# A change to a kernel

A Trainium2 kernel in raw Bass. Each change is traced through the code before it is run; then its result is given, and at the end why.

## The inputs

From the reference program:

~~~python
D_MODEL = 1024
BATCH = 1
SEQ = 512
DEPTH = 2
CTX_LEN = 256
GRID_W = 64
EPS = 1e-6
FOURIER_GROUPS = 4
FOURIER_GD = 64
FOURIER_W = FOURIER_GROUPS * FOURIER_GD
ATT_HEADS = 8
ATT_KV_HEADS = 2
ATT_GROUP = ATT_HEADS // ATT_KV_HEADS
HEAD_DIM = 64
ATT_W = ATT_HEADS * HEAD_DIM
ATT_KV_W = ATT_KV_HEADS * HEAD_DIM
HG_HEADS = 4
HG_DK = 64
HG_DV = 64
HG_W = HG_HEADS * HG_DK
MIX_W = FOURIER_W + ATT_W + HG_W
OFF_FOURIER = 0
OFF_Q = OFF_FOURIER + FOURIER_W
OFF_K = OFF_Q + ATT_W
OFF_V = OFF_K + ATT_KV_W
OFF_FF = OFF_V + ATT_KV_W
OFF_FB = OFF_FF + HG_W
OFF_I = OFF_FB + HG_W
OFF_HQ = OFF_I + HG_W
OFF_G = OFF_HQ + HG_W
PROJ_W = OFF_G + HG_W
D_FF = -(-8 * D_MODEL // (3 * 256)) * 256
ROPE_THETA = 10000.0
Q_BLOCK = 128
HG_CHUNK = 64
N_EVEN = (DEPTH + 1) // 2
N_ODD = DEPTH // 2
D_FF_2 = 2816
NORM_EPS = 1e-6
ATTN_HEADS = 8
ATTN_WIDTH = ATTN_HEADS * HEAD_DIM
ROT_DIM = HEAD_DIM // 4
ROPE_THETA_2 = 500000.0
MOBA_BLOCK = 256
MOBA_TOPK = 3
MOBA_Q_CHUNK = 32
def setup_inputs(seed=0):
    out = dict(first_inputs(seed))
    for name, value in second_inputs(seed + 1).items():
        if name != "x":
            out[name + "_2"] = value
    return out
def setup_inputs(seed=0):
    import zlib
    import numpy as np
    out = dict(_drawn_inputs(seed))
    spreads = {}
    factors = {'q_norm': 8.0,
     'k_norm': 8.0,
     'hg_norm': 4.688,
     'lru_gate_a_b_2': 39.458,
     'lru_gate_x_b_2': 8.0}
    for name, (base, spread) in spreads.items():
        noise = np.random.default_rng([zlib.crc32(name.encode()), seed]).standard_normal(out[name].shape)
        drawn = base * np.exp(spread * noise) if base else spread * noise
        out[name] = __import__('jax').numpy.asarray(drawn.astype(out[name].dtype))
    for name, factor in factors.items():
        out[name] = (out[name] * factor).astype(out[name].dtype)
    return out
~~~

## The kernel

This version passes the check below. Parts that the changes do not touch are left out, as marked.

~~~python
import numpy as np
import concourse.bass as bass
from concourse import mybir
F32 = mybir.dt.float32
F32R = mybir.dt.float32r
U8 = mybir.dt.uint8
ALU = mybir.AluOpType
ACT = mybir.ActivationFunctionType
AX_X = mybir.AxisListType.X
P = 128
D = 1024
NC = D // P
SEQ, CTX = 512, 256
TOK = SEQ + CTX
BANK = 512
DEPTH = 2
HD = 64
DFF = 2816
GROUPS = [8, 8, 6]
PANEL = NC * 2 * P
EPS = 1e-6
MOD = 6 * NC
SH_A, SC_A, G_A, SH_F, SC_F, G_F = (NC * j for j in range(6))
UF, UQ, UK, UV, UFF, UFB, UI, UHQ, UG, UN = 0, 2, 6, 7, 8, 10, 12, 14, 16, 18
# ... lines 25 to 30 left out
    at, n = {}, 0
# ... lines 32 to 36 left out
        at[name] = n
# ... lines 38 to 41 left out
    at, n = {}, 0
# ... lines 43 to 54 left out
FIRST, N_PANELS = panel_starts()
# ... lines 56 to 62 left out
def entered_stages():
    return {FIRST[name] for l in range(DEPTH) for name in (f"a{l}.up0", f"in{l}", f"b{l}.up0")}
def wide_starts():
    return entered_stages() | {FIRST[f"out{l}"] for l in range(DEPTH)}
def late_starts():
    return [FIRST[name] for name in LATE]
def split_steps():
    at, n, wide = {}, 1, wide_starts()
    for i in range(N_PANELS):
        at[i] = []
        while n < N_PANELS and n <= i + (3 if i >= FOUR else 1) and len(at[i]) < 2:
            if earlier_of(n) is not None and earlier_of(n) >= i:
                break
            if n == FIRST["out0"] + 1:
# ... lines 77 to 79 left out
        if i == FIRST["out0"] - 1:
# ... lines 81 to 84 left out
    first = FIRST["out0"]
    at["mo"] += [n for n in at[first] if n == first + 2]
    at[first] = [n for n in at[first] if n != first + 2]
    for first in late_starts():
        own = range(first, first + 4)
        at["late", first] = [n for i in own for n in at[i] if n not in own]
# ... lines 91 to 96 stand in the diff
BEGUN = 6
SPLITS = split_steps()
ENTERED = entered_stages() | {0} | {FIRST[name] + p for name in ("ff0.up0", "wi1", "ff1.up0") for p in range(2)}
def place(m):
    return {4: 4, 5: 7, 6: 5}.get(m, m if m < 4 else (1, 0, 3, 2)[(m - 7) % 4])
# ... lines 102 to 107 left out
class Signal:
    def __init__(self, sem, by=1):
        self.sem, self.by, self.n, self.at, self.final = sem, by, 0, {}, False
    def up(self, instruction, *keys):
        instruction.then_inc(self.sem, self.by)
        self.n += self.by
        for key in keys:
            self.at[key] = self.n
    def mark(self, *keys):
        for key in keys:
            self.at[key] = self.n
    def __getitem__(self, key):
        if self.final:
            return self.sem, self.at[key]
        return self.sem, self.at.get(key, 1)
    def now(self):
        return self.sem, max(self.n, 1)
# ... lines 125 to 130 left out
def program(nc, xT, cvec, cols, panels, ada_panels, w_four, lru_gates, mats, rope1, rope2, dft_x, dft_c, masks,
            causal, head_mask, head_rows, out):
    def semaphore(name):
        return nc.semaphore(name).__enter__()
    block_summed = Signal(semaphore("block_summed"))
    matmul_done = Signal(semaphore("matmul_done"))
    panel_high = Signal(semaphore("panel_high"))
    panel_low = Signal(semaphore("panel_low"))
    scalar_wrote = Signal(semaphore("scalar_wrote"))
    vector_wrote = Signal(semaphore("vector_wrote"))
    gpsimd_wrote = Signal(semaphore("gpsimd_wrote"))
    panel_landed = [Signal(semaphore(f"panel_landed_{s}"), 16) for s in range(2)]
    start_landed = [Signal(semaphore(f"start_landed_{s}"), 16) for s in range(8)]
    ada_landed = [Signal(semaphore(f"ada_landed_{s}"), 16) for s in range(2)]
    next_ada_landed = [Signal(semaphore(f"next_ada_landed_{s}"), 16) for s in range(2)]
    const_landed = Signal(semaphore("const_landed"), 16)
# ... lines 147 to 158 stand in the diff
        def __init__(self, at):
            self.at = at
        def take(self, name, shape, dt=F32):
            t = nc.alloc_sbuf_tensor_at(name, shape, dt, offset=self.at)
            self.at += -(-int(np.prod(shape[1:])) * (1 if dt is U8 else 4) // 32) * 32
            assert self.at <= base + 219 * 1024 - 256, (name, self.at)
            return t
    keep = Shelf(base)
    X = keep.take("X", [P, NC, TOK])
    raw = keep.take("raw", [P, 2, PANEL])
    WH = [keep.take(f"WH{s}", [P, NC, 2 * P], F32R) for s in range(2)]
    WL = [keep.take(f"WL{s}", [P, NC, 2 * P], F32R) for s in range(2)]
# ... lines 171 to 176 stand in the diff
    for s in (2, 3):
        top = Shelf(base + 219 * 1024 - 256 - (4 - s) * 2 * 4 * PANEL)
        WH.append(top.take(f"WH{s}", [P, NC, 2 * P], F32R))
        WL.append(top.take(f"WL{s}", [P, NC, 2 * P], F32R))
    eps = keep.take("eps", [P, 1])
    one = keep.take("one", [P, 1])
    spare = keep.take("spare", [P, 1])
    RC = keep.take("RC", [P, TOK // P])
    cv = keep.take("cv", [P, NC, 32])
    HM = keep.take("HM", [P, 4])
    sh = keep.take("sh", [P, NC, 32])
    shb = keep.take("shb", [P, 4])
    PS = nc.psum_tensor("PS", [P, 8, BANK], F32).__enter__()
    ONES, EYE, BO, RQ, D0, D1, R0, R1, R2, DC, DS = (M[:, j, :] for j in range(11))
    first = -(-keep.at // 256) * 256
    shelf = Shelf(first)
    ring_start = [shelf.take(f"ada_start{s}", [P, NC, 2 * P]) for s in range(6)]
    mix1 = []
    for l in range(DEPTH):
        shelf = Shelf(first if l == 0 else base + 219 * 1024 - 256 - UN * TOK * 4)
        b = {"U": shelf.take(f"U_{l}", [P, UN, TOK])}
        top = shelf.at if l == 0 else first
        shelf = Shelf(top)
        b["XH"] = shelf.take(f"XHp_{l}", [P, NC, TOK], F32R)
        b["XL"] = shelf.take(f"XLp_{l}", [P, NC, TOK], F32R)
        b["ada"] = [shelf.take(f"ada_win{s}_{l}", [P, NC, 2 * P]) for s in range(2)]
        b["AD"] = [shelf.take(f"AD{s}_win_{l}", [P, 2 * P]) for s in range(2)]
        shelf = Shelf(top)
        b["tab"] = shelf.take(f"rope_{l}", [P, 2, TOK])
        b["KK"] = [shelf.take(f"KK{kv}_{l}", [P, TOK]) for kv in range(2)]
# ... lines 207 to 211 left out
        b["QN"] = [shelf.take(f"QN{s}_{l}", [P, TOK if l < DEPTH - 1 else SEQ]) for s in range(2)]
# ... lines 213 to 221 left out
        shelf = Shelf(loop)
        b |= attend_buffers(shelf, f"a{l}", TOK)
        b["at_ada"] = [shelf.take(f"ada_at{s}_{l}", [P, NC, 2 * P]) for s in range(2)]
        shelf = Shelf(top)
        for k in ("F", "QP"):
            b[k] = [shelf.take(f"{k}{d}_{l}", [P, 2, TOK]) for d in range(2)]
# ... lines 228 to 230 left out
        b["S"] = [shelf.take(f"S{d}_{l}", [P, NT, 2, HD]) for d in range(2)]
        b["MK"] = shelf.take(f"MK_{l}", [P, 2, LEVELS, HD], U8)
        b["tot"] = [{h: shelf.take(f"tot{d}{h}_{l}", [P, 2, TOK // h]) for h in (2 << i for i in range(LEVELS))}
                    for d in range(2)]
        b["lb"] = shelf.take(f"lb_{l}", [P, 2, 2])
        b["oml"] = shelf.take(f"oml_{l}", [P, 2, 2])
        shelf = Shelf(top)
        n = TOK if l < DEPTH - 1 else SEQ
# ... lines 239 to 244 stand in the diff
        shelf = Shelf(at)
        b = {k: shelf.take(f"{k}_{name}", [P, NC, n], F32R) for k in order}
        b["GA"] = shelf.take(f"GA_{name}", [P, n])
        return b
    ffn = {"ff0": ffn_buffers("ff0", first, TOK), "ff1": ffn_buffers("ff1", first, SEQ, ("HH", "HL", "XH", "XL"))}
    shelf = Shelf(first)
# ... lines 251 to 254 left out
    for l in range(DEPTH):
        for name in (f"a{l}", f"b{l}"):
            shelf = Shelf(second)
            b = {"Y": shelf.take(f"Y_{name}", [P, NC, SEQ])}
            for k in ("HH", "XH", "XL", "HL"):
                b[k] = shelf.take(f"{k}_{name}", [P, NC, SEQ], F32R)
# ... lines 261 to 263 left out
        low, high = Shelf(second), Shelf(second + 4 * tile)
# ... lines 265 to 268 left out
        lows = Shelf(second).take(f"XLr_{l}", [P, 2 * NC, SEQ], F32R)
        highs = Shelf(second + 4 * tile).take(f"XHr_{l}", [P, NC, SEQ], F32R)
# ... lines 271 to 274 left out
        else:
# ... lines 276 to 282 left out
            b["sp"] = high.take("sp_", [P, 4])
            b["sq"] = high.take("sq_", [P, 4])
            shelf = Shelf(base + 219 * 1024 - 256 - 4 * 4 * PANEL)
# ... lines 286 to 290 left out
    def emit(te, ac, ve, gp, sp):
        emptied = {}
        def bank(b, signal, *key):
            emptied[b] = (signal, key)
        def wait_bank(b):
            if b in emptied:
                signal, key = emptied[b]
                te.wait_ge(*signal[key])
        def fence(eng, stage, *but):
            for s in (B, T, A, V, G):
                value = s[("end", stage)]
                if value[1] > 0 and s not in but:
                    eng.wait_ge(*value)
# ... lines 304 to 307 left out
        def flat(a, n):
            return PS[:, a:a + 2, :].rearrange("p b n -> p (b n)")[:, 0:n]
        def sp_panels():
# ... lines 311 to 316 stand in the diff
                if n == 0:
# ... lines 318 to 328 stand in the diff
            if earlier_of(n) is not None:
                ac.wait_ge(*B[("panel", earlier_of(n))])
            H.up(ac.activation(WH[s].rearrange("p k n -> p (k n)"), raw[:, n % 2, :], ACT.Copy), n)
# ... lines 332 to 336 left out
        def te_gemm(name, n, nk, XH, XL, ctx, ready, evac, beside=None, start=0):
            p0 = FIRST[name]
            for p in range(start, n):
                s = slot_of(p0 + p)
                te.wait_ge(*L[p0 + p])
                for j in range(2):
# ... lines 343 to 348 left out
                    for k in range(nk):
                        if m == 0:
                            ready(k)
                        for q, (w, x) in enumerate(((WH, XH), (WH, XL), (WL, XH))):
# ... lines 353 to 382 left out
        def te_product(to, s, j, k, XH, XL, cols, last, first=0):
# ... lines 384 to 387 left out
        def te_wide(name, stage, n, XH, XL, evac, before, place, beside=None):
# ... lines 389 to 429 left out
        def te_late(name, nk, XH, XL, ready, evac, before, begun=0, lead=2):
            p0 = FIRST[name]
            def products(m, h, ks):
                first = first_k(m)
# ... lines 434 to 537 left out
        def ac_stats(name, ctx, summed, into=RS, part=5, bc=6, between=()):
            n = TOK if ctx else SEQ
            if summed:
                ac.wait_ge(*T[(name, "sum", NC - 1)])
# ... lines 542 to 553 left out
        def ve_normed(name, XH, XL, ctx, gain, shift, ahead=None, after=None):
            ve.wait_ge(*A[(name, "RS")])
            def scale(c):
                if ahead:
                    ahead(c)
                if c >= 2:
                    if not shift and c % 2:
                        ve.wait_ge(*G[(name, "XL", c - 2)])
# ... lines 562 to 591 left out
        def te_normed(name, shift):
            return lambda k: te.wait_ge(*(V if shift or k % 2 == 0 else G)[(name, "XL", k)])
# ... lines 594 to 608 left out
        def te_raw(name, run, XH, XL, ctx, norm_ctx, evac):
# ... lines 610 to 621 left out
            def bias_sum():
                te.wait_ge(*A[(name, "bias parts")])
# ... lines 624 to 627 left out
            def panel(p, at, ready, done):
# ... lines 629 to 659 left out
            panel(0, 0, lambda k: te.wait_ge(*V[(name, "raw", k)]), raw_done)
            panel(1, 4, te_normed(name, True), lambda k, t: None)
        def ac_enter1(name, run, XH, norm_ctx, shift):
            ac.wait_ge(*T[(name, "bias parts")])
# ... lines 664 to 690 left out
        def gp_ada(name, into, signal, panel, back=None):
# ... lines 692 to 694 left out
        def te_ada_parts(name, panel, ring, landed, m):
            te.wait_ge(*landed[(name, panel)])
            wait_bank(4 + m % 2)
            for k in range(NC):
                g = slice(k % 4 * 32, k % 4 * 32 + 32)
                t = te.matmul(PS[g, 4 + m % 2, 0:2 * P], cv[:, k, :], ring[:, k, :], start=k < 4, stop=k >= 4,
                              skip_group_check=True)
            T.up(t, (name, "parts", panel))
        def te_ada_sum(name, panel, AD, m, by):
            te.wait_ge(*by[(name, "parts", panel)])
# ... lines 705 to 710 left out
        def ac_ada_parts(name, panel, AD, m):
            ac.wait_ge(*T[(name, "parts", panel)])
# ... lines 713 to 716 left out
        def ve_ada_parts(name, panel, AD, m):
            ve.wait_ge(*T[(name, "parts", panel)])
# ... lines 719 to 721 left out
            V.up(ve.tensor_copy(AD[m % 2][:], PS[:, 4 + m % 2, 0:2 * P]), (name, "parts", panel))
        def ve_ada_bias(name, panel, m, n=2):
            ve.wait_ge(*T[(name, "ada", panel)])
            ve_ada_add(name, panel, panel, PS[:, 6 + m % 2, 0:4], n)
        def ve_ada_add(name, panel, key, sums, n):
            l, p = panel // (MOD // 2), panel % (MOD // 2)
            scales = SC_A <= 2 * p < SC_A + NC or SC_F <= 2 * p < SC_F + NC
            bias = col("b_ada", l * MOD + p * 2, 2).unsqueeze(2).broadcast_to([P, 2, n])
            V.up(ve.scalar_tensor_tensor(mod[:, l, p * 2:p * 2 + 2, 0:n],
                                         sums.rearrange("p (a b) -> p a b", a=2)[:, :, 0:n],
                                         1.0 if scales else 0.0, bias, ALU.add, ALU.add),
                 (name, "mod", key), (name, "mods"))
# ... lines 734 to 774 left out
        def gp_start():
# ... lines 776 to 778 left out
            gp.wait_ge(*x_landed[0].now())
            for s, panel in enumerate(START):
                gp_ada("st", ring_start[s], start_landed[s], panel)
        def ac_start():
# ... lines 783 to 785 left out
            ac.wait_ge(*A["cv"])
            A.up(ac.activation(sh[:], cv[:], ACT.Copy, scale=0.0))
            ac.wait_ge(*V["consts"])
            for c in range(NC):
                if c % 2 == 0:
                    ac.wait_ge(*x_landed[c // 2].now())
# ... lines 792 to 840 left out
        def te_start():
            te.wait_ge(*V["consts"])
            te_root("wi0", True, False, 0)
            te.wait_ge(*A["cv"])
# ... lines 845 to 894 left out
        def ac_project(l):
# ... lines 896 to 900 left out
            for at, to, ctx in project_spans(l):
                name = run_of(l, at)
                def evac(m, j, name=name, at=at):
                    first = l and at == 0
# ... lines 905 to 932 left out
        def te_head_mean(name, N, sq=0, to=6):
            te.wait_ge(*A[(name, "hsq")])
            for a in range(0, N, BANK):
                wait_bank(to + a // BANK)
# ... lines 937 to 949 left out
        def te_head_spread(name, b, N):
            te.wait_ge(*V[(name[0], "inverse")])
            for a in range(0, N, BANK):
                wait_bank(6 + a // BANK)
# ... lines 954 to 982 left out
        def ac_turned(name, dst, n):
            for j in range(n):
                ac.wait_ge(*T[(name, "turn", j)])
                A.up(ac.activation(dst(j), PS[:, 4 + j % 2, 0:P], ACT.Copy), (name, "turn", j))
        def rows(h):
            return slice(h * HD, (h + 1) * HD)
        def te_attend(name, b, tiles, Q, K, Vt, kv_ready, prep, panels=None, banks=range(4), between=None):
            n = len(tiles)
            def beside(g):
                c, t = divmod(g, n)
                if prep and t < len(prep.parts) and c + 1 < 4:
                    prep.te(c + 1, t, 6 + g % 2)
            def scores(g):
                c, t = divmod(g, n)
                q0, k0, nk, dm = tiles[t]
                if t == 0:
                    te.wait_ge(*G[(name, c, "QR")])
                for k in banks:
                    wait_bank(k)
                for a in range(0, nk, BANK):
                    for h in range(2):
                        m = te.matmul(PS[:, 2 * h + a // BANK, 0:min(BANK, nk - a)], Q(c, h, q0),
                                      K(c, h, k0 + a, min(BANK, nk - a)), start=True, stop=True)
# ... lines 1006 to 1008 left out
            def turn(g, h):
                q0, k0, nk, dm = tiles[g % n]
                nkt, low = nk // P, nk // P // 2
# ... lines 1012 to 1018 stand in the diff
                    m = te.transpose(to, b["PB"][h][:, kt * P:(kt + 1) * P], EYE)
                    if kt == low - 1:
                        T.up(m, (name, "PTa", g, h))
# ... lines 1022 to 1028 stand in the diff
                for k in range(NC):
                    r = slice(k % 4 * 32, k % 4 * 32 + 32)
                    te.matmul(PS[r, to, 2 * P:4 * P], cv[:, k, :], b["at_ada"][g % 2][:, k, :], start=k < 4, stop=k >= 4,
                              skip_group_check=True)
            def panel_sum(g):
                te.wait_ge(*A[(name, "inverses", g)])
                for j in range(2):
                    t = te.matmul(PS[:, 5, 3 * P + 2 * j:3 * P + 2 * j + 2], b["RB"][g % 2][:, P + j * P:2 * P + j * P],
                                  HM[:, 2:4], start=True, stop=True)
                T.up(t, (name, "sum", g))
            def values(g):
# ... lines 1040 to 1042 left out
                if g == 0 and kv_ready:
                    te.wait_ge(*kv_ready())
                for h in range(2):
                    if nk > P:
# ... lines 1047 to 1053 stand in the diff
                        te.matmul(PS[rows(h), to, 0:P], Vt(c, h, k0 // P + kt), b["PT"][g % 2][h][:, kt * P:(kt + 1) * P],
                                  start=kt == 0, stop=kt == nk // P - 1, skip_group_check=True)
                te.wait_ge(*V[(name, "rinv", g)])
                for h in range(2):
                    m = te.matmul(PS[rows(h), to, P:2 * P], b["rinv"][g % 2][:, h:h + 1].broadcast_to([P, HD]), EYE,
                                  start=True, stop=True, skip_group_check=True)
                T.up(m, (name, "O", g))
                bank(to, V, name, "out", g)
            scores(0)
            for g in range(4 * n):
# ... lines 1064 to 1068 left out
                if between:
                    between(g, 1)
                turn(g, 1)
                if g:
# ... lines 1073 to 1083 stand in the diff
                c, t = divmod(g, n)
                if other:
                    other(c, 2 * t + s)
            def exps(g, h):
# ... lines 1088 to 1095 left out
            def turn(g, h):
                q0, k0, nk, dm = tiles[g % n]
                half = nk // P // 2 * P
                if half:
                    ac.wait_ge(*T[(name, "PTa", g, h)])
                    if g >= 2:
# ... lines 1102 to 1112 stand in the diff
            exps(0, 1)
            for g in range(4 * n):
                turn(g, 0)
                if g >= 2:
# ... lines 1117 to 1125 left out
        def ve_attend(name, b, tiles, dest, mask, scale, prep, other=None, panels=None):
            n = len(tiles)
            def beside(g, s):
# ... lines 1129 to 1131 left out
                if prep and s and t < len(prep.parts) and c + 1 < 4:
# ... lines 1133 to 1146 left out
            def turn(g, h):
                q0, k0, nk, dm = tiles[g % n]
                half = nk // P // 2 * P
                ve.wait_ge(*T[(name, "PTb", g, h)])
                if g >= 2:
                    ve.wait_ge(*T[(name, "O", g - 2)])
                V.up(ve.tensor_copy(b["PT"][g % 2][h][:, half:nk], PS[:, 5, 0:nk - half]), (name, "PTb", g, h))
            def panel_bias(g):
                ve.wait_ge(*T[(name, "sum", g)])
                ve_ada_add(name, panels + g, g, PS[:, 5, 3 * P:3 * P + 4], 2 if g < 8 else 1)
            def inverse(g):
                ve.wait_ge(*A[(name, "exp", g, 1)])
                if g >= 2:
                    ve.wait_ge(*T[(name, "O", g - 2)])
# ... lines 1161 to 1168 left out
            for g in range(4 * n):
                turn(g, 0)
                if g >= 2:
                    out(g - 2)
                if g + 1 < 4 * n:
# ... lines 1174 to 1188 stand in the diff
                self.parts = [(0, SEQ), (SEQ, TOK)] if l == 0 else [(0, SEQ)]
            def te(self, c, s, to):
                a, e = self.parts[s]
                wait_bank(to)
# ... lines 1193 to 1195 left out
            def ve(self, c, s, to):
                a, e = self.parts[s]
                ve.wait_ge(*T[(self.name, c, "turned", s)])
                if c >= 2 and s == 0:
                    ve.wait_ge(*G[(self.name, c - 2, "QR")])
                V.up(ve.tensor_tensor(self.b["QN"][c % 2][:, a:e], PS[:, to, 0:e - a], self.b["tab"][:, 1, a:e], ALU.mult),
                     (self.name, c, "sin", s), (self.name, c, "sines"))
        def score_scale(l, sign):
            def of(c, q0, h):
                at = (c * NT + q0 // P) * 2 + h
                return mix1[l]["qs"][:, sign, at:at + 1]
# ... lines 1207 to 1210 left out
        def head_sources(l):
            return [(mix1[l]["U"][:, UK, :], TOK)] + [(mix1[l]["U"][:, UQ + c, :], TOK if l == 0 else SEQ)
                                                      for c in range(4)]
        def rotated_queries(l, c):
            b, name, N = mix1[l], f"at{l}", TOK if l == 0 else SEQ
            q = b["U"][:, UQ + c, 0:N]
            if c:
                gp.wait_ge(*G.now())
            G.up(gp.tensor_tensor(SQ[0][:, 0:N], q, b["CG"][:, 0:N], ALU.mult))
            gp.wait_ge(*G.now())
# ... lines 1221 to 1233 left out
        def te_fourier(l):
# ... lines 1235 to 1245 left out
            def squares(x):
                src, n = heads[x]
                te.wait_ge(*A[(at, "square", x)])
                if x == 0:
                    for a in range(0, n, BANK):
                        wait_bank(6 + a // BANK)
# ... lines 1252 to 1423 left out
        def level_bank(u, g, hh):
            return 4 * (u % 2) + 2 * g + hh
# ... lines 1426 to 1449 left out
        def gp_hgrn(l):
# ... lines 1451 to 1454 left out
            gp.wait_ge(*V[(name, "sum of keys")])
            for u in range(UNITS):
                gp.wait_ge(*T[(name, "level", u, len(hgrn_groups(l)) - 1)])
                if u >= 2:
                    gp.wait_ge(*V[(name, "tot", level_of(u))])
                    gp.wait_ge(*G[(name, "raised", u - 2)])
# ... lines 1461 to 1464 left out
                G.up(t, (name, "raised", u))
        def te_hgrn(l):
            b, name, U, N = mix1[l], f"hg{l}", mix1[l]["U"], TOK if l == 0 else SEQ
            groups = hgrn_groups(l)
            fence(te, f"at{l}")
# ... lines 1470 to 1477 left out
            def self_products(fc):
                if fc == 0:
                    te.wait_ge(*V[(name, "kq")])
                for a in range(0, N, BANK):
                    to = self_bank(l, fc) + a // BANK
                    wait_bank(to)
                    t = te.matmul(PS[:, to, 0:min(N, a + BANK) - a], BO, b["KQ"][:, fc, a:min(N, a + BANK)],
# ... lines 1485 to 1491 stand in the diff
                    te.wait_ge(*V[(name, "QP", d)])
                    te.wait_ge(*keys_ready(l, d))
                else:
                    te.wait_ge(*G[(name, "raised", u - 2)])
                    te.wait_ge(*V[(name, "raised", u - 2)])
# ... lines 1497 to 1502 stand in the diff
                            r = slice(hh * HD, (hh + 1) * HD)
                            to = level_bank(u, g, hh)
                            queries = b["QP"][d][r, f, j * P:(j + 1) * P].rearrange("p (b t) -> p b t", t=2 * h)
                            keys = early if h == HD else slice(0, P)
                            t = te.matmul(PS[keys, to, x * HD:(x + 1) * HD],
                                          U[r, UFF + 2 * d + f, j * P + keys.start:j * P + keys.stop],
                                          queries[:, :, late], start=True, stop=True)
                    T.up(t, (name, "level", u, g))
                    for hh in range(2):
                        bank(level_bank(u, g, hh), A if h == HD else V, name, "pred", u, g, hh)
            def turn_keys(d):
                te.wait_ge(*G[(name, "raised", UNITS - 2 + d)])
# ... lines 1515 to 1522 left out
            def increments(d):
# ... lines 1524 to 1526 left out
                for i, j in enumerate(visits(d)[:-1]):
# ... lines 1528 to 1538 left out
            def into(j, f, hh):
                to = 4 + 2 * f + j // 4
                first = (to, hh) not in opened
                opened.add((to, hh))
                return PS[hh * HD:(hh + 1) * HD, to, (j % 4) * P:(j % 4 + 1) * P], first
            def outputs():
# ... lines 1545 to 1548 left out
                for j in range(N // P):
                    for f in range(2):
                        for hh in range(2):
                            to, first = into(j, f, hh)
                            t = te.matmul(to, b["hVT"][:, j, f * P + hh * HD:f * P + (hh + 1) * HD],
                                          b["att"][:, hh, 2 * j + f, :], start=first, stop=False, skip_group_check=True)
                T.up(t, (name, "outputs"))
            def state_outputs(d):
                te.wait_ge(*V[(name, "S", d)])
                te.wait_ge(*V[(name, "raised", UNITS - 2 + d)])
                for j in range(N // P):
                    i = visits(d).index(j)
                    for f in range(2):
                        for hh in range(2):
                            if i:
                                r = slice(hh * HD, (hh + 1) * HD)
                                to, first = into(j, f, hh)
                                t = te.matmul(to, b["S"][d][r, i, f, :], b["QP"][d][r, f, j * P:(j + 1) * P],
                                              start=False, stop=d == 1, skip_group_check=True)
                T.up(t, (name, "out", d))
            def dense(to, n):
# ... lines 1570 to 1583 stand in the diff
            for d in range(2):
                turn_keys(d)
                increments(d)
            outputs()
# ... lines 1588 to 1597 left out
        def ac_hgrn(l):
            b, name, U, N = mix1[l], f"hg{l}", mix1[l]["U"], TOK if l == 0 else SEQ
            fence(ac, f"at{l}")
# ... lines 1601 to 1605 left out
                A.up(ac.activation(b["F"][d][:], z, ACT.Sigmoid), (name, "sg", d))
                ac.wait_ge(*A.now())
                A.up(ac.activation(z, z, ACT.Sigmoid, scale=-1.0), (name, "sk", d))
            for g in range(3):
# ... lines 1610 to 1617 stand in the diff
            if l:
                for q in SPLITS[FIRST["wo1"]]:
                    ac_split(q)
            for u in (UNITS - 2, UNITS - 1):
                late, early = sides(*level_of(u))
                for g, (c0, c1) in enumerate(hgrn_groups(l)):
                    ac.wait_ge(*T[(name, "level", u, g)])
                    for hh in range(2):
                        ac.wait_ge(*V[(name, "pred", UNITS - 3, g, hh)])
                        A.up(ac.activation(b["att"][early, hh, 2 * c0:2 * c1, late],
                                           PS[early, level_bank(u, g, hh), 0:2 * (c1 - c0) * HD].rearrange(
                                               "p (c t) -> p c t", t=HD), ACT.Copy),
                             (name, "pred", u, g, hh), (name, "preds"))
            for d in range(2):
                for g in range(3):
                    ac.wait_ge(*T[(name, "keys", d, g)])
                    A.up(ac.activation(KT_of(b, d)[:, 2 * g:2 * g + 2, :],
                                       PS[:, key_banks(d)[g], :].rearrange("p (a n) -> p a n", a=2), ACT.Copy),
# ... lines 1636 to 1653 left out
        def ve_hgrn(l):
# ... lines 1655 to 1680 left out
            V.up(ve.tensor_tensor(b["KQ"][:, :, 0:N], U[:, UFF:UFF + 2, 0:N], U[:, UFB:UFB + 2, 0:N], ALU.add),
                 (name, "sum of keys"))
            def block_totals(h):
                for d in range(2):
                    parts = totals(l, d, h).rearrange("p f (b t) -> p f b t", t=2)
                    if h > 1:
# ... lines 1687 to 1692 stand in the diff
                if u >= 2:
                    ve.wait_ge(*V[(name, "tot", (d, h))])
                    ve.wait_ge(*V[(name, "raised", u - 2)])
# ... lines 1696 to 1701 stand in the diff
                for g, (c0, c1) in enumerate(groups):
                    n = 2 * (c1 - c0)
                    ve.wait_ge(*T[(name, "level", u, g)])
                    for hh in range(2):
# ... lines 1706 to 1709 left out
                        V.up(ve.copy_predicated(at[:, :, :, late], mask.broadcast_to([P, n, HD // h, h]),
                                                PS[:, level_bank(u, g, hh), 0:n * HD].rearrange("p (c b t) -> p c b t", c=n, t=h)),
# ... lines 1712 to 1717 left out
            def states(d):
                S = b["S"][d]
                ve.wait_ge(*T[(name, "inc", d)])
                for i, j in enumerate(visits(d)[:-1]):
                    new = PS[:, increment_banks(d)[i // 4], (i % 4) * P:(i % 4 + 1) * P].rearrange("p (f e) -> p f e", f=2)
                    if i == 0:
                        V.up(ve.tensor_copy(S[:, 1], new), (name, "S", d))
# ... lines 1725 to 1730 left out
            ve.wait_ge(*G[(name, "zeros")])
            ve.wait_ge(*table_landed[name])
            for u in range(UNITS):
# ... lines 1734 to 1738 left out
                if u == 2:
                    ve.wait_ge(*V[(name, "sum of keys")])
# ... lines 1741 to 1774 left out
        def ve_square_sum(name, key, u, n, first=False):
# ... lines 1776 to 1789 left out
        def te_out1(l):
            b, name, ctx = mix1[l], f"wo{l}", l == 0
            N = TOK if ctx else SEQ
            def products(m, k):
                s, to, cut = slot_of(FIRST[name] + m // 2), out_bank(l, m), slice(m % 2 * P, (m % 2 + 1) * P)
                if k == 0:
                    te.wait_ge(*L[FIRST[name] + m // 2])
# ... lines 1797 to 1828 left out
        def ac_out1(l):
            b, name, n = mix1[l], f"wo{l}", TOK if l == 0 else SEQ
            for fc in range(2):
                ac.wait_ge(*V[(f"hg{l}", "mixed", fc)])
# ... lines 1833 to 1989 left out
        def ac_boundary(before, producer, result, stage, high, store=None):
# ... lines 1991 to 2202 left out
                        V.up(ve.tensor_tensor(SQ[c][:, 0:SEQ], PS[:, place(2 * c + 1), :], RN[:], ALU.mult), (up, "up", c))
# ... lines 2204 to 2241 left out
        def gp_in2():
            b = mix2[0]
            gp.wait_ge(*B[("panel", FIRST["a0.down2"] + 3)])
# ... lines 2245 to 2365 left out
        def ve_beside_in(m):
            b = mix2[0]
            if 10 <= m < 18:
                i = m - 10
                ve.wait_ge(*T[("mo", "turned", i)])
                if i >= 2:
                    ve.wait_ge(*G[("mo", "rotated", i - 2)])
# ... lines 2373 to 2385 left out
                V.up(ve.tensor_scalar(b["sp"][:], b["sp"][:], 1.0, None, ALU.add), ("lru", "1+e"))
# ... lines 2387 to 2389 left out
                V.up(ve.tensor_tensor(b["sp"][:], b["sp"][:], b["sq"][:], ALU.add))
                ve.wait_ge(*V.now())
                V.up(ve.tensor_scalar(b["sp"][:], b["sp"][:], -8.0, None, ALU.mult), ("lru", "sp"))
            if 10 <= m < 14:
# ... lines 2394 to 2396 left out
                ve.wait_ge(*V[("lru", "sp")])
                V.up(ve.tensor_scalar(r, r, b["sp"][:, c:c + 1], None, ALU.mult))
# ... lines 2399 to 2420 left out
        def gp_moba():
            b = mix2[0]
            gp.wait_ge(*table_landed["mo"])
            for i in range(8):
                gp.wait_ge(*V[("in0", "u", 8 + i)])
                if i:
                    gp.wait_ge(*G.now())
                G.up(gp.tensor_tensor(SQ[0][:, 0:SEQ], b["U"][i], b["tab"][:, 0, :], ALU.mult))
                gp.wait_ge(*G.now())
# ... lines 2430 to 2504 left out
        def te_out2(l):
# ... lines 2506 to 2508 left out
            te_late(name, NC, lambda k: b["XHr"][k], lambda k: b["XLr"][k],
                    lambda k: te.wait_ge(*(G if l and k < NC - 1 else V)[(name, "XL", k)]), evac, name,
# ... lines 2511 to 2544 left out
        def sync_program():
            sp_start()
            sp_panels()
            sp.wait_ge(*out_landed["out"])
# ... lines 2549 to 2691 left out
def rotation(pairs, heads=2, source=None):
    m = np.zeros((P, P), np.float32)
    for h in range(heads):
        base = (source if source is not None else h) * HD
        for first, w in pairs:
# ... lines 2697 to 2750 left out
    return dict(mats=mats, rope1=rope1, rope2=rope2, dft_x=dft(SEQ), dft_c=dft(CTX), masks=masks, causal=causal,
                head_rows=head_rows,
                head_mask=np.concatenate([np.repeat(np.eye(2, dtype=f), HD, 0), np.tile(np.eye(32, 2, dtype=f), (4, 1))], 1))
# ... lines 2754 to 2764 left out
    both = np.concatenate([gate.reshape(D, DFF // P, P), up.reshape(D, DFF // P, P)], 2).reshape(D, 2 * DFF)
    both = column_panels(both)
    out, at = [], 0
# ... lines 2768 to 2771 left out
def lay_out(a):
# ... lines 2773 to 2784 left out
    parts = []
# ... lines 2786 to 2796 left out
    panels = np.concatenate(parts, 0)
# ... lines 2798 to 2805 left out
    return dict(xT=xT, cvec=cvec, cols=np.ascontiguousarray(cols), panels=panels, ada_panels=ada, w_four=w_four,
                lru_gates=gates, **tables())
# ... lines 2808 to 2819 left out
~~~

## The check

Each version is built for the chip and then run in the instruction-level simulator with its race detector on. The run must end, and the outputs must be finite and agree with the reference within bounds. A version can fail by a data race, a semaphore race, a deadlock, NaN or inf, wrong values, a read of memory that it has not written, or a refusal by the build. The simulator fills memory that was never written with NaN and refuses most reads of bytes that still belong to an earlier tile. The race detector takes semaphore waits and drains, with what follows from them, as order. Queue order serves between TensorE's matmuls and transposes, except in the row-tile case below; on another engine it does not order a compute instruction's write after an earlier compute instruction's read, whatever the distance. It also counts as data races, when nothing orders them, two engines on one PSUM bank and 32-partition quadrant, reads included; two matmuls from different row tiles of one tiling mode into one bank and quadrant; and two Pool instructions in which different Q7 cores both read or both write the same 16 partitions, the cores being counted from each operand's start partition. A wait on an engine's compute instruction covers its earlier compute instructions. Most reads of SBUF or PSUM bytes last written under another tensor's name are refused, padding included.

## Change 1, to the kernel above

~~~diff
--- before.py
+++ after.py
@@ -91,6 +91,8 @@
         for i in own:
             at[i] = [n for n in at[i] if n in own]
     return at
+AT_PANELS = 12
+HG_STEPS = [[2], [2, 2, 1, 2, 1, 2]]
 LATE = ["ff1.down2"] + [name for l in range(DEPTH) for name in (f"a{l}.down2", f"out{l}", f"b{l}.down2")]
 PARTS = [slice(0, SEQ // 2), slice(SEQ // 2, SEQ), slice(0, SEQ)]
 WHOLE = 2
@@ -147,12 +149,13 @@
     cvec_landed = Signal(semaphore("cvec_landed"), 16)
     x_landed = [Signal(semaphore(f"x_landed_{i}"), 16) for i in range(4)]
     table_landed = Signal(semaphore("table_landed"), 16)
+    piece_landed = [Signal(semaphore(f"piece_landed_{s}"), 16) for s in range(6)]
     heads_landed = Signal(semaphore("heads_landed"), 16)
     out_landed = Signal(semaphore("out_landed"), 16)
     B, T, H, L, A, V, G = (block_summed, matmul_done, panel_high, panel_low, scalar_wrote, vector_wrote,
                            gpsimd_wrote)
     signals = [B, T, H, L, A, V, G, const_landed, cvec_landed, table_landed, heads_landed, out_landed]
-    signals += x_landed + panel_landed + start_landed + ada_landed + next_ada_landed
+    signals += x_landed + panel_landed + start_landed + ada_landed + next_ada_landed + piece_landed
     arena = nc.sbuf_tensor("arena", [P, 219 * 256], F32).__enter__()
     base = 4352
     class Shelf:
@@ -171,6 +174,7 @@
     C = keep.take("C", [P, NCOL])
     M = keep.take("M", [P, mats.shape[1], P])
     mod = keep.take("mod", [P, DEPTH, MOD, 2])
+    stats = keep.at
     SQ = [keep.take(f"SQ{s}", [P, TOK]) for s in range(2)]
     SS = keep.take("SS", [P, TOK])
     RS = keep.take("RS", [P, TOK])
@@ -239,6 +243,14 @@
         halves_out = shelf.take(f"out_{l}", [P, 2 * NC, n], F32R)
         b["XHo"] = [halves_out[:, i, :] for i in ((0, 1, 2, 3, 8, 9, 4, 5), (0, 1, 2, 12, 13, 14, 8, 9))[l]]
         b["XLo"] = [halves_out[:, i, :] for i in ((10, 11, 12, 13, 14, 15, 6, 7), (3, 4, 5, 15, 6, 7, 10, 11))[l]]
+        piece = 4 * 4 * 2 * P
+        spare_at = base + 219 * 1024 - 256 - piece if l == 0 else base + 219 * 1024 - 256 - UN * TOK * 4 - 2 * piece
+        ad = (first if l == 0 else base + 219 * 1024 - 256 - UN * TOK * 4) + UK * TOK * 4
+        shelf = Shelf(ad)
+        b["hg_AD"] = [shelf.take(f"AD{s}_hg_{l}", [P, 2 * P]) for s in range(2)]
+        b["pieces"] = [nc.alloc_sbuf_tensor_at(f"piece{s}_{l}", [P, NC // 2, 2 * P], F32, offset=at)
+                       for s, at in enumerate([stats + i * piece for i in range(3)] + [spare_at]
+                                              + ([spare_at + piece, shelf.at] if l else []))]
         mix1.append(b)
     ring_start += mix1[0]["ada"]
     def ffn_buffers(name, at, n, order=("XH", "XL", "HH", "HL")):
@@ -311,6 +323,9 @@
             for n in range(N_PANELS):
                 if n == FIRST["wo0"] + 2:
                     sp_ada_panels()
+                    sp_hgrn_panels(0)
+                if n == FIRST["wo1"] + 2:
+                    sp_hgrn_panels(1)
                 if n >= 2:
                     sp.wait_ge(*L[n - 2])
                 panel_landed[n % 2].up(sp.dma_start(raw[:, n % 2, :], panels[n]), n)
@@ -318,11 +333,31 @@
                     sp_x()
         def sp_ada_panels():
             fence(sp, "fo0")
-            for g in range(MOD // 2):
+            for g in range(AT_PANELS):
                 if g >= 2:
                     sp.wait_ge(*T[("at0", "O", g - 2)])
                 next_ada_landed[g % 2].up(sp.dma_start(mix1[0]["at_ada"][g % 2].rearrange("p k n -> p (k n)"),
                                                   ada_panels[MOD // 2 + g]), ("at0", g))
+        def hgrn_panel(l, m):
+            return MOD // 2 + AT_PANELS + l * sum(HG_STEPS[0]) + m
+        def hgrn_steps(l):
+            n = 0
+            for u, count in enumerate(HG_STEPS[l]):
+                yield u - 1, list(range(n, n + count))
+                n += count
+        def sp_hgrn_panels(l):
+            pieces, name = mix1[l]["pieces"], f"hg{l}"
+            fence(sp, f"fo{l}")
+            sp.wait_ge(*G[(f"at{l}", 3, "QR")])
+            if l == 0:
+                sp.wait_ge(*T[("at0", "O", AT_PANELS - 1)])
+            for q in range(2 * sum(HG_STEPS[l])):
+                s, h = q % len(pieces), q % 2
+                if q >= len(pieces):
+                    sp.wait_ge(*T[(name, "half", q - len(pieces))])
+                piece_landed[s].up(sp.dma_start(pieces[s].rearrange("p k n -> p (k n)"),
+                                                ada_panels[hgrn_panel(l, q // 2)][:, h * PANEL // 2:(h + 1) * PANEL // 2]),
+                                   (name, q))
         def ac_split(n):
             s = slot_of(n)
             ac.wait_ge(*panel_landed[n % 2][n])
@@ -1012,7 +1047,7 @@
                 te.wait_ge(*A[(name, "exp", g, h)])
                 wait_bank(4)
                 wait_bank(5)
-                if panels and h and g >= 2:
+                if panels and h and 2 <= g < AT_PANELS + 2:
                     panel_sum(g - 2)
                 for kt in range(nkt):
                     to = PS[:, 4, kt * P:(kt + 1) * P] if kt < low else PS[:, 5, (kt - low) * P:(kt - low + 1) * P]
@@ -1022,7 +1057,7 @@
                         bank(4, A, name, "PTa", g, h)
                 T.up(m, (name, "PTb", g, h))
                 bank(5, V, name, "PTb", g, h)
-                if panels and h and g >= 2:
+                if panels and h and 2 <= g < AT_PANELS + 2:
                     bank(5, V, name, "mod", g - 2)
             def panel_parts(g, to):
                 te.wait_ge(*next_ada_landed[g % 2][(name, g)])
@@ -1047,7 +1082,7 @@
                         te.wait_ge(*A[(name, "PTa", g, h)])
                     te.wait_ge(*V[(name, "PTb", g, h)])
                 wait_bank(to)
-                if panels:
+                if panels and g < AT_PANELS:
                     panel_parts(g, to)
                 for kt in range(nk // P):
                     for h in range(2):
@@ -1073,11 +1108,6 @@
                     values(g - 1)
                 beside(g)
             values(4 * n - 1)
-            if panels:
-                for g in (4 * n - 2, 4 * n - 1):
-                    wait_bank(5)
-                    panel_sum(g)
-                    bank(5, V, name, "mod", g)
         def ac_attend(name, b, tiles, scale, other=None, panels=None):
             n = len(tiles)
             def beside(g, s):
@@ -1102,11 +1132,11 @@
                         ac.wait_ge(*T[(name, "O", g - 2)])
                     A.up(ac.activation(b["PT"][g % 2][h][:, 0:half], PS[:, 4, 0:half], ACT.Copy), (name, "PTa", g, h))
             def inverses(g):
-                w = 3 * P if panels else P
+                w = 3 * P if panels and g < AT_PANELS else P
                 ac.wait_ge(*T[(name, "O", g)])
                 if g >= 2:
                     ac.wait_ge(*V[(name, "out", g - 2)])
-                    if panels:
+                    if panels and g < AT_PANELS + 2:
                         ac.wait_ge(*T[(name, "sum", g - 2)])
                 A.up(ac.activation(b["RB"][g % 2][:, 0:w], PS[:, 6 + g % 2, P:P + w], ACT.Copy), (name, "inverses", g))
             exps(0, 0)
@@ -1174,15 +1204,13 @@
                     maxima(g + 1, 0)
                     maxima(g + 1, 1)
                 turn(g, 1)
-                if panels and g >= 2:
+                if panels and 2 <= g < AT_PANELS + 2:
                     panel_bias(g - 2)
                 inverse(g)
                 beside(g, 0)
                 beside(g, 1)
             for g in (4 * n - 2, 4 * n - 1):
                 out(g)
-                if panels:
-                    panel_bias(g)
         class AxialQueries:
             def __init__(self, l):
                 self.l, self.b, self.name = l, mix1[l], f"at{l}"
@@ -1485,7 +1513,7 @@
                                   start=True, stop=True)
                     bank(to, V, name, "self", fc)
                 T.up(t, (name, "self", fc))
-            def level(u):
+            def level(u, sums=None):
                 d, h = level_of(u)
                 late, early = sides(d, h)
                 if u < 2:
@@ -1497,6 +1525,8 @@
                 for g, (c0, c1) in enumerate(groups):
                     for hh in range(2):
                         wait_bank(level_bank(u, g, hh))
+                    if g and sums:
+                        sums(steps[-1], level_bank(u, g, 0), BANK // 2)
                     for x in range(2 * (c1 - c0)):
                         j, f = c0 + x // 2, x % 2
                         for hh in range(2):
@@ -1570,14 +1600,44 @@
                 wait_bank(to)
                 for _ in range(n):
                     te.matmul(PS[:, to, :], BO, U[:, UQ, 0:SEQ], start=True, stop=True)
+            def panel_parts(m, to):
+                wait_bank(to)
+                for q in (2 * m, 2 * m + 1):
+                    piece = q % len(b["pieces"])
+                    te.wait_ge(*piece_landed[piece][(name, q)])
+                    for k in range(4):
+                        t = te.matmul(PS[k * 32:k * 32 + 32, to, 0:2 * P], cv[:, q % 2 * 4 + k, :],
+                                      b["pieces"][piece][:, k, :], start=q % 2 == 0, stop=q % 2 == 1,
+                                      skip_group_check=True)
+                    T.up(t, (name, "half", q))
+                bank(to, A, name, "parts", m)
+            def panel_sums(ms, to, at):
+                if not at:
+                    wait_bank(to)
+                for i, m in enumerate(ms):
+                    te.wait_ge(*A[(name, "parts", m)])
+                    for j in range(2):
+                        a = at + 4 * i + 2 * j
+                        t = te.matmul(PS[:, to, a:a + 2], b["hg_AD"][m % 2][:, j * P:(j + 1) * P], HM[:, 2:4],
+                                      start=True, stop=True)
+                    T.up(t, (name, "sum", m))
+                if not at:
+                    bank(to, V, name, "mod", ms[-1])
+            steps = dict(hgrn_steps(l))
             for g in range(3):
                 turn_values(g)
                 if g == 1:
-                    dense(5, 4)
+                    for m in steps[-1]:
+                        panel_parts(m, 4 + m)
+                    dense(3, 2)
             for u in range(UNITS):
-                level(u)
+                level(u, panel_sums if l == 0 and u == 0 else None)
+                if l and u - 1 in steps:
+                    panel_sums(steps[u - 1], 3, 0)
                 if l and u < 5:
-                    dense(7, 2)
+                    dense(7, 1)
+                    for m in steps[u]:
+                        panel_parts(m, 7)
                 if u == 5:
                     self_products(0)
                     self_products(1)
@@ -1610,8 +1670,17 @@
                 ac.wait_ge(*T[(name, "v", g)])
                 A.up(ac.activation(b["hVT"][:, 2 * g:2 * g + 2, :],
                                    PS[:, 6 + g % 2, :].rearrange("p (a n) -> p a n", a=2), ACT.Copy), (name, "v", g))
+            def panel_parts(m, to):
+                ac.wait_ge(*T[(name, "half", 2 * m + 1)])
+                if m >= 2:
+                    ac.wait_ge(*T[(name, "sum", m - 2)])
+                A.up(ac.activation(b["hg_AD"][m % 2][:], PS[:, to, 0:2 * P], ACT.Copy), (name, "parts", m))
+            for m in range(2):
+                panel_parts(m, 4 + m)
             for fc in range(2):
                 A.up(ac.activation(U[:, UG + fc, 0:N], U[:, UG + fc, 0:N], ACT.Silu), (name, "g", fc))
+            for m in range(2, sum(HG_STEPS[l])):
+                panel_parts(m, 7)
             ac.wait_ge(*T[(name, "self", 1)])
             for k in (3, 4, 5) if l else (4, 5):
                 ac_out_half(l, k)
@@ -1687,6 +1756,7 @@
                         ve.wait_ge(*V[(name, "tot", (d, h))])
                     V.up(ve.tensor_tensor(b["tot"][d][2 * h][:].unsqueeze(3), parts[:, :, :, 0:1], parts[:, :, :, 1:2],
                                           ALU.mult), (name, "tot", (d, 2 * h)))
+            steps = dict(hgrn_steps(l))
             def raised(u):
                 d, h = level_of(u)
                 ve.wait_ge(*T[(name, "level", u, len(groups) - 1)])
@@ -1696,6 +1766,12 @@
                 else:
                     ve.wait_ge(*V[(name, "QP", d)])
                 V.up(raise_queries(ve, l, u, own_features(l, 0)), (name, "raised", u))
+                if u - 1 in steps:
+                    ve.wait_ge(*T[(name, "sum", steps[u - 1][-1])])
+                for i, m in enumerate(steps.get(u - 1, [])):
+                    panel, at = hgrn_panel(l, m), 4 * i + (0 if l else BANK // 2)
+                    ve_ada_add(name, panel, m, PS[:, 3 if l else level_bank(0, 1, 0), at:at + 4],
+                               2 if panel < MOD // 2 + 8 else 1)
             def preds(u):
                 d, h = level_of(u)
                 late, early = sides(d, h)
~~~

### Trace

1. The hunks in order.
 - Constants: `AT_PANELS = 12`, `HG_STEPS`.
 - Six semaphores `piece_landed`, added to `signals`.
 - `stats = keep.at`, ahead of SQ/SS/RS.
 - Buffers `hg_AD` (2×1024 bytes) and `pieces` (4096 bytes each), laid over other storage.
 - SP: `sp_ada_panels` cut to 12, and `sp_hgrn_panels(0/1)` at `wo0`+2 and `wo1`+2.
 - Attention on TensorE, ScalarE and VectorE: panel work bounded by 12 and 14, tail sums removed.
 - HGRN TensorE: `panel_parts` (banks 4, 5, 7), `panel_sums` (bank 2 for l=0, bank 3 for l=1), dense moved to bank 3.
 - HGRN ScalarE: `panel_parts` copies to `hg_AD`.
 - HGRN VectorE: `ve_ada_add` after `raised(u)`.

2. Panel arithmetic. MOD=48, so layer 1 owns panels 24..47. Attention does 24..35. `hgrn_panel(0,m)` = 36+m gives 36, 37. `hgrn_panel(1,m)` = 38+m, m=0..9, gives 38..47. Every panel is done once. Widths: the old rule was 2 for g<8; the new one is `panel < MOD // 2 + 8`, the same threshold, and all HGRN panels take 1. Panel 36 is p=12, column 24 = SH_F, so only feed-forward entries move later than attention; SH_A, SC_A and G_A (p 0..11) stay in at0.

3. Mathematics of the halves. A piece is [128,4,256], 1024 floats, and half h takes columns h·1024..., k = 4h..4h+3. `cv[:, q % 2 * 4 + k, :]` picks that k. Output quadrant k takes start on even q, then accumulates on odd q. Skill page PSUM says `first_mm` clears bank × written quadrants, so four column tiles do not clear each other. The contraction has 128 rows, so these are not different row tiles. `HM[:, 2:4]` sums the quadrants as before. Values agree.

4. Attention bounds. The sum for g-2 runs for g=2..13, so panels 0..11. At g=11 `inverses` writes width 3P; at g=12, width P, and it waits `T sum 10`, because 12<14. At g=13 it waits sum 11. At g=14 nothing but `O` reads that RB. `panel_bias` has the same bounds 2..13, and `bank(5, V, ..., "mod", g - 2)` is met by it. `panel_parts` needs `next_ada_landed` only for g<12, matching the 12 DMAs. The removed tails on TensorE and VectorE leave no wait without its increment.

5. DMA signalling. l=0: four halves, four pieces, no reuse. l=1: 20 halves, six pieces; q=6 waits `half 0`, q=19 waits `half 13`. TensorE waits `piece_landed[piece][(name, q)]` before that half, so each semaphore has only one DMA in flight; the danger named in the DMA page (two DMAs filling one count) does not arise. Slots 0..3 carry over from layer 0 after its halves were consumed.

6. Can SP block something HGRN needs? At `wo1`+2 SP stops until `half 13`, so panel wo1+2 comes late. `ac_hgrn` splits `SPLITS[FIRST["wo1"]]` only after all `panel_parts` calls and `self 1`. TensorE's halves need earlier DMAs and ScalarE's copies. Whether an earlier split wants wo1+2 depends on `FOUR`, which is left out; slots 2 and 3 lie inside U_1, which speaks against that.

7. ScalarE/TensorE cycle, l=1. TensorE writes parts 0→bank 4, 1→bank 5 after values 1, then values 2. ScalarE finishes its three value copies and then copies parts 0, 1. Level 0, then sums [0,1] in bank 3, then dense in bank 7, parts 2 and 3. Part 3 waits `A parts 2`, which needs `half 5` and `sum 0`: both earlier. u=1 sums [2,3], part 4; u=4 parts 8, 9; u=5 sums [8,9]. ScalarE's part m needs sum m-2, always issued earlier: part 9 needs sum 7, made at u=4 before parts 8, 9. No cycle.

8. VectorE side, l=1. `raised(u)` for u=0..5 waits the last sum of `steps[u-1]`, then reads bank 3. The next `panel_sums` does `wait_bank(3)` on `V mod ms[-1]`. The raise precedes the wait on the sum, and TensorE's level u+1 needs only raised u-1, so neither waits in a circle. Level banks for l=1 are 0,1 and 4,5 with one group of four tiles; banks 3 and 7 are clear of them. Level 1's `wait_bank` on 4 and 5 goes through `A parts`.

9. l=0, bank 2. `sums(steps[-1], level_bank(u, g, 0), BANK // 2)` runs after the loop's `wait_bank`. Group 1's matmuls fill columns 0..255 if the groups are 4 and 2 tiles; the group table is left out, and six tiles at 128 columns fit 512 as 4+2. Later `start` flags clear bits, not data, as the PSUM page states. VectorE reads after both the last group of level 0 and `sum 1`. Reuse at u=2 waits `V pred 0,1,0`; the order of raised(0) and preds(0) is partly left out. With raised first, the pred wait covers the read.

10. Bytes under the pieces. SQ0, SQ1, SS, RS are 4×3072 = 12288 = 3×4096 exactly. `rotated_queries` writes SQ[0] on GpSimd; `QR` of chunk 3 follows its sines and hence TensorE's turn, so SP's wait on `G[(at, 3, "QR")]` closes that user. The head statistics come ahead of attention. The next SQ users in HGRN's tail follow the output matmuls, later on TensorE than every half.

11. `hg_AD` and the sixth piece: 2048+4096 = 6144 = slots UK and UV. ScalarE writes `hg_AD` after `fence(ac, at)`. The piece over UV is loaded after QR 3; chunk 3's turn stands on TensorE behind the first `values`, which needs the turned V, so U's value rows have been read.

12. Spare pieces. For l=0 the top 4096 bytes may be under `at_ada`; SP waits `O 11`, which comes after the last reader of it. For l=1 they sit just below U_1, where `at_ada` is unused. Whether an HGRN buffer reaches there cannot be summed, since NCOL and several takes are left out. The write into SQ-named storage by HGRN engines in unseen lines is likewise open.

13. Readers of the moved mods. Panels 36..47 are feed-forward entries, and their readers stand behind HGRN 1, whose last VectorE results are issued later than `raised(5)`. New operands are legal: ScalarE and VectorE read PSUM in fp32, one PSUM input each, and DMA touches SBUF only.

14. Weighing: no fault follows from the printed lines. The riskiest access is the piece DMA over SQ..RS and UV while attention still runs, closed by `sp.wait_ge(*G[(f"at{l}", 3, "QR")])`. The residue is the unseen layout under the spare pieces and VectorE's unseen order. The forecast is a pass.

Verdict before the run: it passes the check (chance of passing: 75 in 100).

### Result

The version passed the check. It also gave the right result on a Trainium2 chip.

## Why change 1 passed

A near version failed with a data race:

~~~text
PsumBankConflict: PSUM bank conflict (core 0): DVE READ(PS) and the earlier PE WRITE(PS) both use PSUM bank 3, partitions 0-31, and nothing orders them: the earlier instruction is PE instruction #7264 and engine DVE is only synchronized with PE instructions through #7262.
Prior Instruction I-9906 :  PE Matmult out=[dt.float32@PS_set+1542:[[4096, 128], [1, 2]]] in=[dt.float32@HM_71_set+2:[[4, 128], [1, 2]], dt.float32@AD1_hg_1_223_set+128:[[256, 128], [1, 128]]] start_tensor_calc=True stop_tensor_calc=True tile_size=(128, 128) tile_position=(0, 0)  update:S[matmul_done]++1
[cut]
~~~

From that version to this one:

~~~diff
--- before.py
+++ after.py
@@ -1767,7 +1767,8 @@
                     ve.wait_ge(*V[(name, "QP", d)])
                 V.up(raise_queries(ve, l, u, own_features(l, 0)), (name, "raised", u))
+                if u - 1 in steps:
+                    ve.wait_ge(*T[(name, "sum", steps[u - 1][-1])])
                 for i, m in enumerate(steps.get(u - 1, [])):
                     panel, at = hgrn_panel(l, m), 4 * i + (0 if l else BANK // 2)
-                    ve.wait_ge(*T[(name, "sum", m)])
                     ve_ada_add(name, panel, m, PS[:, 3 if l else level_bank(0, 1, 0), at:at + 4],
                                2 if panel < MOD // 2 + 8 else 1)
~~~

The weak place is bank 3 in layer 1, where `panel_sums` writes up to two panels side by side: `a = at + 4 * i + 2 * j`, one `T.up` per panel. VectorE's `ve_ada_add` is given a four-column slice per panel of that same bank and reads from it. Disjoint columns do not help. The check and the PSUM page both count a conflict by bank and 32-partition quadrant, not by address.

The near version waited for `T[(name, "sum", m)]` inside the loop, so nothing held the first panel's read behind the second panel's matmuls. The message fits. `PS_set+1542` is 3×512+6, which is bank 3, column 6: i=1, j=1, the last matmul of a pair, reading `AD1`. VectorE was synchronized only through #7262, likely the first panel's last matmul, while #7264 is the second's.

This version waits once, before the loop, on `steps[u - 1][-1]`. A wait on an engine's compute instruction covers its earlier compute instructions, so the whole batch has left TensorE. In the other direction, `bank(to, V, name, "mod", ms[-1])` holds the next batch until the last read. The near version was not run on the chip; the PSUM page says that two such accesses raise the collision there when they overlap in time.

The trace in hindsight. The forecast was right. Step 8 decided it: it states the wait for the last sum and the `wait_bank(3)` on the return. Of these waits it asks only about a cycle, though, and never says that waiting per panel would collide; step 14 ranks the piece DMA higher.

Step 4 is false in "nothing but `O` reads that RB": the printed `O` matmuls read `Vt`, `PT`, `rinv` and `EYE`, and the wait guarding RB is `V[(name, "out", g - 2)]`.

Step 8 is too narrow in "needs only raised u-1": the printed `wait_bank(level_bank(u, g, hh))` also holds level u+1 for the `pred` of level u-1. That makes no circle, since TensorE issues the sums that `raised(u)` waits for before level u+1.

Step 11 leaves a gap: the sixth piece also covers the last 1024 bytes of UK.

Steps 8 and 9 (groups), 6 (`FOUR`), 12 (layout) and 13 (order after `raised(5)`) rest on left-out lines. The pass settles those doubts for the simulator, and the chip run gave the right result.

To carry over. When several small results are packed into one PSUM bank and 32-partition quadrant for another engine, check that the reader's waits before its first read cover the last write of the batch, and that the next batch's waits cover the last read; separate columns are not enough.
